# A change to a kernel

A Trainium2 kernel in raw Bass. Each change is traced through the code before it is run; then its result is given, and at the end why.

## The inputs

From the reference program:

~~~python
D_MODEL = 1024
BATCH = 1
SEQ = 1024
DEPTH = 1
DEC_BATCH = 8
DEC_SEQ = 16
PAST_LEN = 512
CHUNK = 64
SB_HEADS = 8
SB_HEAD_DIM = 64
SB_WIDTH = SB_HEADS * SB_HEAD_DIM
SB_Q_BLOCK = 128
HG_HEADS = 4
HG_KEY_DIM = 128
HG_VAL_DIM = 128
HG_KEY_WIDTH = HG_HEADS * HG_KEY_DIM
HG_VAL_WIDTH = HG_HEADS * HG_VAL_DIM
HG_BLOCK = 16
NORM_EPS = 1e-6
IN_SIZES = (SB_WIDTH, SB_WIDTH, SB_WIDTH, SB_WIDTH,
            HG_KEY_WIDTH, HG_KEY_WIDTH, HG_VAL_WIDTH, HG_VAL_WIDTH,
            D_MODEL, D_MODEL)
IN_WIDTH = sum(IN_SIZES)
kernel_name = 'stickbreak_hgrn2_streaming_step'
_drawn_inputs = setup_inputs
def setup_inputs(seed: int = 0) -> dict:
    key = jax.random.key(seed)
    ks = jax.random.split(key, 16)
    f32 = jnp.float32
    nrm = lambda k, shape: jax.random.normal(k, shape, f32)
    return {
        'x_prompt': nrm(ks[0], (BATCH, SEQ, D_MODEL)),
        'x_sample': nrm(ks[1], (DEC_BATCH, DEC_SEQ, D_MODEL)),
        'cache_sb_k': nrm(ks[2], (DEPTH, DEC_BATCH, PAST_LEN, SB_HEADS, SB_HEAD_DIM)),
        'cache_sb_v': nrm(ks[3], (DEPTH, DEC_BATCH, PAST_LEN, SB_HEADS, SB_HEAD_DIM)),
        'state_hgrn': 0.5 * nrm(ks[4], (DEPTH, DEC_BATCH, HG_HEADS, HG_KEY_DIM, HG_VAL_DIM)),
        'g_pre': 1.0 + 0.02 * nrm(ks[5], (DEPTH, D_MODEL)),
        'w_in': nrm(ks[6], (DEPTH, D_MODEL, IN_WIDTH)) * D_MODEL ** -0.5,
        'b_gate': 0.02 * nrm(ks[7], (DEPTH, 2 * D_MODEL)),
        'hg_lb_raw': 0.1 * nrm(ks[8], (DEPTH + 1, HG_KEY_WIDTH)),
        'hg_norm_g': 1.0 + 0.02 * nrm(ks[9], (DEPTH, HG_HEADS, HG_VAL_DIM)),
        'w_branch_a': nrm(ks[10], (DEPTH, SB_WIDTH, D_MODEL)) * SB_WIDTH ** -0.5,
        'w_branch_b': nrm(ks[11], (DEPTH, HG_VAL_WIDTH, D_MODEL)) * HG_VAL_WIDTH ** -0.5,
        'w_out': nrm(ks[12], (DEPTH, D_MODEL, D_MODEL)) * D_MODEL ** -0.5,
        'g_post': 1.0 + 0.02 * nrm(ks[13], (DEPTH, D_MODEL)),
    }
def setup_inputs(seed=0):
    import zlib
    import numpy as np
    out = dict(_drawn_inputs(seed))
    spreads = {}
    factors = {}
    for name, (base, spread) in spreads.items():
        noise = np.random.default_rng([zlib.crc32(name.encode()), seed]).standard_normal(out[name].shape)
        drawn = base * np.exp(spread * noise) if base else spread * noise
        out[name] = jnp.asarray(drawn.astype(out[name].dtype))
    for name, factor in factors.items():
        out[name] = (out[name] * factor).astype(out[name].dtype)
    return out
~~~

## The kernel

This version passes the check below. Parts that the changes do not touch are left out, as marked.

~~~python
from contextlib import ExitStack
import numpy as np
import concourse.bass as bass
from concourse import mybir
F32 = mybir.dt.float32
F32R = mybir.dt.float32r
ALU = mybir.AluOpType
ACT = mybir.ActivationFunctionType
P = 128
D = 1024
SEQ, STREAMS, DSEQ, PAST = 1024, 8, 16, 512
TOK = SEQ + STREAMS * DSEQ
WIN = 384
NW = TOK // WIN
KT_N = D // P
PAIRS = 4
DH = 64
QW = 512
NS = 24
PIECES = 3
EPS = 1e-6
BIG = 3.0e38
BLK = 32
NBLK = SEQ // BLK
NT = TOK // P
# ... lines 26 to 34 left out
def attention_steps():
    return [(wd, j, h) for wd in range(SEQ // QW) for j in range(4 * wd + 3, -1, -1) for h in range(2)]
STEPS = attention_steps()
assert len(STEPS) == NS
def diagonal(n):
    wd, j, _ = STEPS[n]
    return j >= 4 * wd
def first_col(n):
    wd, j, _ = STEPS[n]
    return P * max(j - 4 * wd, 0)
def diagonals_until(n):
    return sum(diagonal(i) for i in range(n + 1))
DIAGS = diagonals_until(NS - 1)
def sums_until(n):
    return sum(STEPS[i][1] > 0 for i in range(n + 1))
SUMS = sums_until(NS - 1)
def spread(weights, total):
    out, acc, done = [], 0.0, 0
    for w in weights:
        acc += w
        upto = int(round(total * acc / sum(weights)))
        out.append(list(range(done, upto)))
        done = upto
    return out
B_STEPS = NS + 3
B_PIECES = spread([700 if n < 2 else max(QW - first_col(n), 300) if n < NS else 400 for n in range(B_STEPS)], 12 * PIECES)
A_STEPS = 3 + NT + 3
A_PIECES = spread([5, 4, 4] + [2] * (A_STEPS - 3), 12 * PIECES)
def ended(pieces):
    return [x // PIECES for x in pieces if x % PIECES == PIECES - 1]
MERGE = [("gate", dm, kind) for dm in range(3) for kind in range(2)] + [("branch", dm, 0) for dm in range(3)]
for _dm in range(3, 8):
    MERGE += [("gate", _dm, 0), ("gate", _dm, 1), ("branch", _dm, 0)]
def gate_window_no(dm, kind, w):
    return 3 * GATE_G0 + 6 * dm + 3 * kind + w
def win_of(g):
    if g < GATE_G0:
        return 3 * g
    if g >= OUT_G0:
        return OUT_W0 + 3 * (g - OUT_G0)
    what, dm, kind = MERGE[g - GATE_G0]
    assert what == "gate"
    return gate_window_no(dm, kind, 0)
GATE_B_SLOT = (8, 7, 6, 8, 7, 8, 7, 8)
def slot_user_before(dm, kind):
    slot = dm if kind == 0 else GATE_B_SLOT[dm]
    return max([d for d in range(dm) if GATE_B_SLOT[d] == slot], default=-1)
ROW_OF = (4, 5, 6, 3, 0, 1, 2, 7)
def prologue_window(i):
    return (i % 2, i // 2) if i < 6 else (i // 3, i % 3)
def output_product(n):
    return divmod(n, 3) if n < 18 else (6 + n % 2, (n - 18) // 2)
def tile_rank(n):
    wd, j, _ = STEPS[n]
    return 4 * wd + 3 - j
def rows_until(n):
    return sum(tile_rank(i) > 0 for i in range(n + 1))
def sum_rows_until(n):
    return sum(tile_rank(i) > 1 for i in range(n + 1))
SPLITS, SUM_SPLITS = rows_until(NS - 1), sum_rows_until(NS - 1)
GROUPS = ((0, 4), (4, 8), (8, 9))
OUT_STEP = (5, 9, 10)
MS_STEP = (6, 10, 11)
STACK_STEPS = (9, 10, 11)
RELOAD_STEPS = (7, 9, 11)
def build(nc, xT, wch, ckT, cv, st, c1, c2, yT, okT, ov, osp, oss, spill):
    with ExitStack() as ctx:
        off = [0]
        base = nc.sbuf_base + (-nc.sbuf_base) % 32
        ctx.enter_context(nc.sbuf_tensor("arena", [P, (nc.sbuf_usable_end - base) // 4 - 16], F32))
        limit = (nc.sbuf_usable_end - base) - 64
        def at(name, shape, dt, offset):
            size = 4 * int(np.prod(shape[1:]))
            assert offset + size <= limit, (name, offset + size, limit)
            return nc.alloc_sbuf_tensor_at(name, shape, dt, offset=base + offset)
        def take(name, shape, dt=F32):
            o = off[0]
            off[0] += 4 * int(np.prod(shape[1:]))
            off[0] += (-off[0]) % 32
            return at(name, shape, dt, o), o
        def over(offset):
            o = [offset]
            def place(name, shape, dt=F32):
                t = at(name, shape, dt, o[0])
                o[0] += 4 * int(np.prod(shape[1:]))
                return t
            return place
        def sem(name):
            return ctx.enter_context(nc.semaphore(name))
        xh, _ = take("xh", [P, KT_N, TOK], F32R)
        xl, _ = take("xl", [P, KT_N, TOK], F32R)
        wr, wl, wh = [], [], []
        for i in range(3):
            t, o = take(f"wr{i}", [P, KT_N, P])
            wr.append(t)
            wl.append(at(f"wl{i}", [P, KT_N, P], F32R, o))
        for i in range(2):
            wh.append(take(f"wh{i}", [P, KT_N, P], F32R)[0])
        k1, _ = take("k1", [P, C1_W])
        lbv, _ = take("lbv", [P, 5, 4])
        ngate, _ = take("ngate", [P, 16])
        slot_order = (0, 1, 7, 8, 2, 3, 4, 5, 6)
        stage, slots = [], {}
        for name, m in zip(("qT", "kT", "zA", "v_nat", "hq", "kb", "lf", "i_nat", "zB"), slot_order):
            t, o = take(name, [P, TOK])
            stage.append(t)
            slots[m] = at(f"slot{m}", [P, TOK], F32, o)
            if m == 0:
                slots_base = o
        qT, kT, zA, v_nat, hq, kb, lf, i_nat, zB = stage
        qlo = at("qlo", [P, TOK], F32R, slots_base)
        xres = at("xres", [P, KT_N, TOK], F32, slots_base)
        work = off[0]
        KT_, kt_o = take("KTc", [P, STREAMS, PAST])
        V_, v_o = take("Vc", [P, STREAMS, 4, P])
        KS = [at(f"KS{h}", [P, SEQ], F32R, v_o + 4 * SEQ * h) for h in range(2)]
        QS = [at(f"QS{h}", [P, SEQ], F32R, v_o + 4 * SEQ * (2 + h)) for h in range(2)]
        k2, _ = take("k2", [P, C2_W])
        qbd, _ = take("qbd", [P, STREAMS, 2, DSEQ])
        kTs, _ = take("kTs", [P, P])
        vs, _ = take("vs", [P, P])
        zAs, _ = take("zAs", [P, P])
        tmpT = [take(f"tmpT{i}", [P, WIN])[0] for i in range(2)]
        negtri_r, _ = take("negtri_r", [P, P], F32R)
        negones_r, _ = take("negones_r", [P, P], F32R)
        bm, _ = take("bm", [P, NBLK + STREAMS])
        be, _ = take("be", [P, NBLK + STREAMS])
        gg, _ = take("gg", [P, NBLK + STREAMS])
        em, _ = take("em", [P, STREAMS])
        bt_o = off[0]
        E = [take(f"E{i}", [P, QW])[0] for i in range(3)]
        SPH = [take(f"SPH{i}", [P, QW], F32R)[0] for i in range(2)]
        SPL = [take(f"SPL{i}", [P, QW], F32R)[0] for i in range(2)]
        SUM = [take(f"SUM{h}", [P, QW])[0] for h in range(2)]
        SUH = [take(f"SUH{h}", [P, QW], F32R)[0] for h in range(2)]
        SUL = [take(f"SUL{h}", [P, QW], F32R)[0] for h in range(2)]
        aw_o = off[0]
        Aw = [take(f"Aw{i}", [P, QW])[0] for i in range(2)]
        hrs_s, _ = take("hrs_s", [P, P])
        place = over(bt_o)
# ... lines 175 to 177 left out
        EK = place("EK", [P, TOK])
        EQ = place("EQ", [P, TOK])
# ... lines 180 to 200 left out
        OC, HSQ, HRS = (oc, oc, oc_s), (hsq, hsq, hsq_s), (hrs, hrs, hrs_s)
# ... lines 202 to 217 left out
        bank = [ctx.enter_context(nc.psum_tensor(f"bank{i}", [P, 512], F32)) for i in range(8)]
        CH, Z, OB, TB, XB = bank[0:2], bank[2:5], bank[5], bank[6], bank[7]
        UA, UB = (bank[2], bank[4]), (bank[3], bank[5])
        def cst(d, t, name):
            o, n = d[name]
            return t[:, o:o + n]
# ... lines 224 to 241 left out
        s_ev = sem("window_out_of_psum")
# ... lines 243 to 254 left out
        s_qkl = sem("keys_queries_low")
# ... lines 256 to 274 left out
        s_kout = sem("k_stored")
# ... lines 276 to 348 left out
        def need(eng, s, v):
            if v > 0:
                eng.wait_ge(s, v)
        def chunk_done(eng, g):
            if g < 0:
                return
            if g == 0:
                eng.wait_ge(s_win, 5)
            elif GATE_G0 <= g < OUT_G0 and MERGE[g - GATE_G0][0] == "branch":
                eng.wait_ge(s_u, 3 * MERGE[g - GATE_G0][1] + 3)
            else:
                eng.wait_ge(s_win, win_of(g) + 3)
        def attention_over(eng, p):
            need(eng, s_a, NS * (p + 1))
            need(eng, s_S, SUMS * (p + 1))
        def recurrence_over(eng, p, norm=True):
            need(eng, s_ss, 2 * (p + 1))
            if norm:
                need(eng, s_hg, 3 * (p + 1))
            need(eng, s_gs, 2 * (p + 1))
            need(eng, s_ch, NBLK * (p + 1))
            need(eng, s_hki, p + 1)
            need(eng, s_hqd, p + 1)
        block = ctx.enter_context(nc.Block())
        @block.sync
        def _(sp):
            def load_chunk(g):
                chunk_done(sp, g - 3)
                sp.dma_start(wr[g % 3][:, :, :], wch[g].rearrange("p (k c) -> p k c", c=P)).then_inc(s_raw[g % 3], 16)
            def load_x(w, half):
                r = slice(4 * half, 4 * half + 4)
                sp.dma_start(xw[w][:, r, :], xT[:, r, w * WIN:(w + 1) * WIN]).then_inc(s_x[w][half], 16)
            def store_kv(pp):
                sp.wait_ge(s_ev, win_of(1 + (8 * pp if pp else 0)) + 3)
                sp.dma_start(okT[pp], kT[:, :]).then_inc(s_kout, 16)
                sp.wait_ge(s_te, 6 * pp + 3)
                sp.dma_start(ov[pp].rearrange("(t s) c -> s t c", s=P), v_nat[:, :].rearrange("s (t c) -> s t c", c=P)).then_inc(s_vout, 16)
            load_x(0, 0)
            load_x(0, 1)
            sp.dma_start(k1[:, :], c1).then_inc(s_c, 16)
            sp.dma_start(k2[:, :], c2).then_inc(s_c, 16)
            load_chunk(0)
            load_x(1, 0)
            load_x(1, 1)
            load_chunk(1)
            load_x(2, 0)
            load_x(2, 1)
            for g in range(2, 7):
                load_chunk(g)
            store_kv(0)
            for p in range(PAIRS):
                recurrence_over(sp, p - 1)
                if p:
                    sp.wait_ge(s_sso, 16 * p)
                    sp.wait_ge(s_so, 16 * p)
                    sp.wait_ge(s_os, p)
                else:
                    sp.wait_ge(s_xlo, NW * 4)
                    sp.wait_ge(s_xsa, NW * 3)
                sp.dma_start(KT_[:, :, :], ckT[p].rearrange("i d s -> d i s")).then_inc(s_kv[0], 16)
                for g in range(4 + 8 * p + 3, 8 + 8 * p + 2):
                    load_chunk(g)
                sp.wait_ge(s_qk, NS * (p + 1))
                sp.dma_start(V_[:, :, :, :].rearrange("s i j c -> s i (j c)"), cv[p].rearrange("i s n -> s i n")).then_inc(s_kv[1], 16)
                load_chunk(8 + 8 * p + 2)
                sp.wait_ge(s_gA, 2 * (p + 1))
                sp.dma_start(spill[p, :, 0:SEQ], zA[:, 0:SEQ]).then_inc(s_spA, 16)
                sp.wait_ge(s_zs, 3 * (p + 1))
                recurrence_over(sp, p - 1)
                sp.dma_start(S0s[:, :, :], st[p].rearrange("i c v -> c i v")).then_inc(s_S0l, 16)
                sp.wait_ge(s_gs, 2 * (p + 1))
                sp.dma_start(spill[p, :, SEQ:TOK], zAs[:, :]).then_inc(s_spA, 16)
                if p == PAIRS - 1:
                    sp.wait_ge(s_os, PAIRS)
                    sp.wait_ge(s_hki, PAIRS)
                    sp.wait_ge(s_hqd, PAIRS)
                    sp.wait_ge(s_spA, 32 * (PAIRS - 1))
                    for t in range(3):
                        sp.dma_start(graw[:, ROW_OF[t], :], spill[t]).then_inc(s_gr[t], 16)
                for g in range(8 + 8 * p + 3, 12 + 8 * p + 3):
                    load_chunk(g)
                sp.wait_ge(s_ch, NBLK * (p + 1))
                sp.dma_start(osp[p], St[NBLK % 8][:, :]).then_inc(s_so, 16)
                sp.wait_ge(s_hg, 3 * (p + 1))
                sp.dma_start(spill[PAIRS + p], zB[:, :]).then_inc(s_spB, 16)
                sp.wait_ge(s_ss, 2 * (p + 1))
                sp.dma_start(oss[p].rearrange("i c v -> c i v"), S0s[:, :, :]).then_inc(s_sso, 16)
                if p + 1 < PAIRS:
                    store_kv(p + 1)
            recurrence_over(sp, PAIRS - 1)
            sp.wait_ge(s_h3, NT * PAIRS)
            sp.wait_ge(s_hm, 3 * PAIRS)
            sp.wait_ge(s_spA, 32 * PAIRS)
            sp.wait_ge(s_spB, 16 * PAIRS)
            for t in range(3, 8):
                sp.dma_start(graw[:, ROW_OF[t], :], spill[t]).then_inc(s_gr[t], 16)
            for g in range(39, 64):
                load_chunk(g)
            sp.wait_ge(s_ml, 10)
            sp.dma_start(xres[:, :, :], xT).then_inc(s_xr, 16)
            for w in range(NW):
                for lo, hi in ((0, 3), (3, 6), (6, 8)):
                    if lo < 6:
                        sp.wait_ge(s_yo, 2 * w + lo // 3 + 1)
                    else:
                        sp.wait_ge(s_yo3, w + 1)
                    r = slice(lo, hi)
                    sp.dma_start(yT[:, r, w * WIN:(w + 1) * WIN], yb[:, r, w * WIN:(w + 1) * WIN]).then_inc(s_out, 16)
            sp.wait_ge(s_out, 16 * 3 * NW)
            sp.wait_ge(s_kout, 16 * PAIRS)
            sp.wait_ge(s_vout, 16 * PAIRS)
            sp.wait_ge(s_so, 16 * PAIRS)
            sp.wait_ge(s_sso, 16 * PAIRS)
        @block.tensor
        def _(pe):
            def product(g, w, q, n=None):
                n = win_of(g) + w if n is None else n
                if q == 0:
                    if w == 0:
                        pe.wait_ge(s_whi, g + 1)
                        pe.wait_ge(s_wlo, g + 1)
                    need(pe, s_ev, n - 1)
                for m in range(8 * q, 8 * q + 8):
                    k, part = m // 3, m % 3
# ... lines 473 to 483 left out
                    if m == 23:
                        i.then_inc(s_win, 1)
            def transpose_window(n, idx, src):
                pe.wait_ge(s_ev, n + 1)
                need(pe, s_te, idx)
                for t in range(3):
                    i = nc.tensor.transpose(TB[:, t * P:(t + 1) * P], src[:, t * P:(t + 1) * P], ident)
                i.then_inc(s_tr, 1)
            def turn_attention(pp, w12):
                c, w = divmod(w12, 3)
                if c == 2:
                    transpose_window(win_of(8 * pp if pp else 0) + w12, 6 * pp + w, tmpT[(12 * pp + w) % 2])
            def turn_recurrence(p, w12):
                c, w = divmod(w12, 3)
                if c == 2:
                    transpose_window(win_of(4 + 8 * p) + w12, 6 * p + 3 + w, tmpT[(12 * p + 6 + w) % 2])
            def x_square_sum(w):
                pe.wait_ge(s_xsa, 3 * (w + 1))
                for r in range(2):
                    i = nc.tensor.matmul(Z[w][:, 0:WIN], negones, xsa[w % 2][:, r, :], start=(r == 0), stop=(r == 1))
                i.then_inc(s_xms, 1)
            pe.wait_ge(s_c, 32)
            x_square_sum(0)
            for i12 in range(12):
                c, w = prologue_window(i12)
                for q in range(PIECES):
                    if (i12, q) in ((0, 2), (2, 1)):
                        x_square_sum(1 + i12 // 2)
                    product(c, w, q, i12)
                if i12:
                    turn_attention(0, i12 - 1)
            turn_attention(0, 11)
            for p in range(PAIRS):
                need(pe, s_ch, NBLK * p)
                need(pe, s_atm, NT * p)
                need(pe, s_ss, 2 * p)
                late = []
                for n in range(B_STEPS):
                    if n < NS:
                        wd, j, h = STEPS[n]
                        c0, t = first_col(n), NS * p + n
                        if n == 0:
                            pe.wait_ge(s_qkh, 6 * (p + 1))
                            pe.wait_ge(s_qkl, 4 * (p + 1))
                        need(pe, s_a, t - 2)
                        c0 = min(c0, QW // 2)
                        keys, queries = slice(j * P, (j + 1) * P), slice(wd * QW + c0, (wd + 1) * QW)
                        head = slice(DH * h, DH * h + DH)
                        nc.tensor.matmul(Z[n % 3][:, c0:QW], KS[h][:, keys], QS[h][:, queries], start=True, stop=False)
                        nc.tensor.matmul(Z[n % 3][:, c0:QW], KS[h][head, keys], qlo[head, queries],
                                         start=False, stop=True).then_inc(s_qk, 1)
                    mid = len(B_PIECES[n]) // 2
                    for x in B_PIECES[n][:mid]:
                        product(4 + 8 * p + x // 9, x // 3 % 3, x % 3)
                    if 2 <= n <= NS + 1:
                        m = n - 2
                        wd, j, h = STEPS[m]
                        c0, t, q = first_col(m), NS * p + m, tile_rank(m)
                        def add(weights, rows, lo):
                            return nc.tensor.matmul(Z[m % 3][:, lo:QW], weights, rows[:, lo:QW], start=False, stop=True,
                                                    skip_group_check=True)
                        if q == 0:
                            pe.wait_ge(s_cr, 2)
                            pe.wait_ge(s_sp, t + 1)
                            i = add(negtri, E[m % 3], c0)
                        else:
                            pe.wait_ge(s_sph, SPLITS * p + rows_until(m))
                            add(negtri_r[:, :], SPH[m % 2], c0)
                            cs = first_col(m - 2)
                            if q == 1:
                                pe.wait_ge(s_S, SUMS * p + sums_until(m - 2))
                                add(negones, SUM[h], cs)
                            else:
                                pe.wait_ge(s_Sh, SUM_SPLITS * p + sum_rows_until(m))
# ... lines 558 to 560 left out
                            pe.wait_ge(s_spl, SPLITS * p + rows_until(m))
                            i = add(negtri_r[:, :], SPL[m % 2], c0)
                        i.then_inc(s_cum, 1)
                    for x in B_PIECES[n][mid:]:
                        product(4 + 8 * p + x // 9, x // 3 % 3, x % 3)
                    if n >= 3:
                        m = n - 3
                        wd, j, h = STEPS[m]
                        c0, t = first_col(m), NS * p + m
                        if m == 0:
                            need(pe, s_oc, 3 * p)
# ... lines 572 to 586 left out
                for m in range(A_STEPS):
                    if m == 0:
# ... lines 589 to 591 left out
                        qall = qbd[:, :, :, :].rearrange("p i h t -> p (i h t)")
                        nc.tensor.matmul(Z[2][:, 0:256], kTs[:, :], qall, start=True, stop=True).then_inc(s_zs, 1)
                        for half in (1, 0):
                            for j2 in range(2):
# ... lines 596 to 630 left out
                    if m >= 3:
# ... lines 632 to 637 left out
                        if c < NT:
# ... lines 639 to 641 left out
                            if c >= 7:
                                pe.wait_ge(s_hl, 3 * p + 1)
                            nc.tensor.transpose(XB[:, 0:P], lf[:, c * P:(c + 1) * P], ident).then_inc(s_kt, 1)
                            pe.wait_ge(s_hqd, p + 1)
                            pe.wait_ge(s_hki, p + 1)
# ... lines 647 to 701 left out
                        if c in MS_STEP:
# ... lines 703 to 707 left out
                            if g:
                                pe.wait_ge(s_hl, 3 * p + g)
                            nc.tensor.matmul(XB[:, 0:n], negones, HSQ[g][:, 0:n], start=True, stop=True).then_inc(s_hm, 1)
                    else:
                        for x in A_PIECES[m]:
# ... lines 713 to 746 left out
            def y_square_sum(w, last):
                if last:
                    pe.wait_ge(s_yq, 20 + 2 * w)
                    nc.tensor.matmul(Z[w][:, 0:WIN], no4[:, :], ysq[w][:, :], start=False, stop=True).then_inc(s_yn, 1)
                else:
                    pe.wait_ge(s_ya, 3 * (KT_N - 3) + w + 1)
                    nc.tensor.matmul(Z[w][:, 0:WIN], no4[:, :], ysa[w][:, :], start=True, stop=False)
# ... lines 754 to 767 left out
        def _(act):
            def evacuate(n, dst, waits):
                for s, v in waits:
                    need(act, s, v)
                act.wait_ge(s_win, n + 1)
                nc.scalar.activation(dst, CH[n % 2][:, 0:WIN], ACT.Copy).then_inc(s_ev, 1)
            def tmp_free(idx):
                pair, r = divmod(idx - 2, 12)
                if idx < 2:
                    return
                half, r = divmod(r, 6)
                act.wait_ge(s_silu if r >= 3 else s_tr, 6 * pair + 3 * half + r % 3 + 1)
            def silu(n, idx, half, dst, waits):
                t = tmpT[idx % 2][:, :]
                tmp_free(idx)
                act.wait_ge(s_win, n + 1)
                nc.scalar.activation(t, CH[n % 2][:, 0:WIN], ACT.Exp, scale=-1.0).then_inc(s_ex, 1)
                evacuate(n, dst, waits)
                act.wait_ge(s_ex, half + 1)
                nc.scalar.activation(t, t, ACT.Ln, bias=1.0).then_inc(s_sg1, 1)
                act.wait_ge(s_sg1, half + 1)
                nc.scalar.activation(t, t, ACT.Exp, scale=-1.0).then_inc(s_sg, 1)
            def window_attention(pp, w12):
                c, w = prologue_window(w12) if pp == 0 else divmod(w12, 3)
                n = win_of(8 * pp if pp else 0) + w12
                cols = slice(w * WIN, (w + 1) * WIN)
                copies = (s_cp, 5 * pp)
                if c == 0:
                    for s, v in ((s_qk, NS * pp), copies):
                        need(act, s, v)
                    act.wait_ge(s_win, n + 1)
                    nc.scalar.activation(qT[:, cols], CH[n % 2][:, 0:WIN], ACT.Copy, scale=DH ** -0.5).then_inc(s_ev, 1)
                elif c == 1:
                    evacuate(n, kT[:, cols], ((s_qk, NS * pp), copies, (s_kout, 16 * pp)))
                elif c == 2:
                    tmp_free(12 * pp + w)
                    evacuate(n, tmpT[(12 * pp + w) % 2][:, :], ())
                else:
                    silu(n, 12 * pp + 3 + w, 6 * pp + w, zA[:, cols], (copies, (s_spA, 32 * pp)))
            def high_parts(pp, what):
                if what == 0:
                    act.wait_ge(s_ev, win_of(8 * pp if pp else 0) + 6)
                    if pp:
                        act.wait_ge(s_os, pp)
                    else:
                        act.wait_ge(s_xlo, 4 * NW)
                        act.wait_ge(s_xsa, 3 * NW)
                for h in range(2):
                    own, other = slice(DH * h, DH * h + DH), slice(DH * (1 - h), DH * (1 - h) + DH)
                    dst, src = ((KS[h][own, :], kT), (QS[h][own, :], qT), (QS[h][other, :], qT))[what]
                    nc.scalar.activation(dst, src[own, 0:SEQ], ACT.Copy).then_inc(s_qkh, 1)
            def window_recurrence(p, w12):
                c, w = divmod(w12, 3)
                n = win_of(4 + 8 * p) + w12
                cols = slice(w * WIN, (w + 1) * WIN)
                if c == 0:
                    evacuate(n, hq[:, cols], ((s_h3, NT * p),))
                elif c == 1:
                    need(act, s_at, NT * p)
                    need(act, s_hke, 2 * p)
                    act.wait_ge(s_win, n + 1)
                    nc.scalar.activation(kb[:, cols], CH[n % 2][:, 0:WIN], ACT.Exp).then_inc(s_ev, 1)
                elif c == 2:
                    tmp_free(12 * p + 6 + w)
                    evacuate(n, tmpT[(12 * p + 6 + w) % 2][:, :], ())
                else:
                    silu(n, 12 * p + 9 + w, 6 * p + 3 + w, zB[:, cols], ((s_spB, 16 * p),))
            def forget(p, w):
                k = kb[:, w * WIN:(w + 1) * WIN]
                act.wait_ge(s_ev, win_of(5 + 8 * p) + w + 1)
                nc.scalar.activation(k, k, ACT.Ln, bias=1.0).then_inc(s_f1, 1)
                act.wait_ge(s_f1, 3 * p + w + 1)
                nc.scalar.activation(k, k, ACT.Exp, scale=-1.0, bias=lbv[:, 4, p:p + 1]).then_inc(s_f, 1)
                act.wait_ge(s_f, 3 * p + w + 1)
                need(act, s_kt, NT * p)
                nc.scalar.activation(lf[:, w * WIN:(w + 1) * WIN], k, ACT.Ln, scale=-1.0, bias=1.0).then_inc(s_lf, 1)
            def window_gate(dm, kind, w):
                n = gate_window_no(dm, kind, w)
                s = slots[dm if kind == 0 else GATE_B_SLOT[dm]][:, w * WIN:(w + 1) * WIN]
                if w == 0:
                    gate_slot_free(dm, kind)
                act.wait_ge(s_win, n + 1)
                nc.scalar.activation(s, CH[n % 2][:, 0:WIN], ACT.Exp, scale=-1.0,
                                     bias=ngate[:, 8 * kind + dm:8 * kind + dm + 1]).then_inc(s_ev, 1)
                act.wait_ge(s_ev, n + 1)
                nc.scalar.activation(s, s, ACT.Ln, bias=1.0).then_inc(s_g1, 1)
                act.wait_ge(s_g1, 6 * dm + 3 * kind + w + 1)
                nc.scalar.activation(s, s, ACT.Exp, scale=-1.0).then_inc(s_sig, 1)
            def gate_slot_free(dm, kind):
                if dm < 2:
                    act.wait_ge(s_qk, NS * PAIRS)
                    act.wait_ge(s_av, NS * PAIRS)
                    act.wait_ge(s_cp, 5 * PAIRS)
                    act.wait_ge(s_kout, 16 * PAIRS)
                    act.wait_ge(s_vout, 16 * PAIRS)
                    act.wait_ge(s_spA, 16 * (2 * PAIRS - 1))
                if dm == 2:
                    act.wait_ge(s_h3, NT * PAIRS)
                    act.wait_ge(s_spB, 16 * PAIRS)
                need(act, s_mg, 3 * (slot_user_before(dm, kind) + 1))
            def gated_high(t):
                act.wait_ge(s_gr[t], 16)
                nc.scalar.activation(gh[:, ROW_OF[t], :], graw[:, ROW_OF[t], :], ACT.Copy).then_inc(s_gh, 1)
            nc.scalar.preload_act_table_set("natural_log_exp_and_others")
            def square_x(w, r):
                act.wait_ge(s_x[w][r // 2], 16)
                if r == 0:
                    need(act, s_xms, w - 1)
                else:
                    need(act, s_xsa, 3 * w + r - 2)
                dst = xsa[w % 2] if r == 0 else xsq[(3 * w + r) % 2]
                nc.scalar.activation(dst[:, :, :], xw[w][:, 2 * r:2 * r + 2, :], ACT.Square).then_inc(s_xsq, 1)
            for r in range(4):
                square_x(0, r)
# ... lines 882 to 912 left out
            for p in range(PAIRS):
                recurrence_over(act, p - 1, norm=False)
                late = []
                for n in range(B_STEPS):
                    if n < NS:
# ... lines 918 to 920 left out
                        need(act, s_S, SUMS * p + (sums_until(n - 3) if n >= 3 else 0))
                        nc.scalar.activation(E[n % 3][:, c0:QW], Z[n % 3][:, c0:QW], ACT.Exp).then_inc(s_E, 1)
                        act.wait_ge(s_E, t + 1)
                        nc.scalar.activation(E[n % 3][:, c0:QW], E[n % 3][:, c0:QW], ACT.Ln, bias=1.0).then_inc(s_L, 1)
                    if 2 <= n <= NS + 1:
                        m = n - 2
# ... lines 927 to 929 left out
                        if m < 2:
                            need(act, s_hg, 3 * p)
                        nc.scalar.activation(Aw[m % 2][:, c0:QW], Z[m % 3][:, c0:QW], ACT.Exp).then_inc(s_a, 1)
                    for c, w in late:
                        if c == 1:
# ... lines 935 to 1014 left out
            def y_rstd(w):
                act.wait_ge(s_yn, w + 1)
                nc.scalar.activation(yrs[w][:, :], Z[w][:, 0:WIN], ACT.Ln, scale=-1.0 / D, bias=eps_col).then_inc(s_yl, 1)
                act.wait_ge(s_yl, w + 1)
                nc.scalar.activation(yrs[w][:, :], yrs[w][:, :], ACT.Exp, scale=-0.5).then_inc(s_yr, 1)
            act.wait_ge(s_u, 24)
            for n in range(3 * KT_N):
                k, w = output_product(n)
                act.wait_ge(s_win, OUT_W0 + n + 1)
                need(act, s_ya, 3 * (k - 2) + w + 1 if k > 1 else 0)
                dst = ysa[w] if k == 0 else ysq[w]
                nc.scalar.activation(dst[:, :], CH[n % 2][:, 0:WIN], ACT.Square).then_inc(s_yq, 1)
                nc.scalar.activation(yb[:, k, w * WIN:(w + 1) * WIN], CH[n % 2][:, 0:WIN], ACT.Copy,
                                     scale=gpost[:, k:k + 1]).then_inc(s_ev, 1)
                if n in (20, 22):
                    y_rstd(n // 2 - 10)
            y_rstd(2)
        @block.vector
        def _(dve):
            V = nc.vector
            def split_weights(g):
                dve.wait_ge(s_raw[g % 3], 16 * (g // 3 + 1))
                chunk_done(dve, g - 2)
                V.tensor_copy(wh[g % 2][:, :, :], wr[g % 3][:, :, :]).then_inc(s_whi, 1)
                dve.wait_ge(s_whi, g + 1)
                V.tensor_tensor(wl[g % 3][:, :, :], wr[g % 3][:, :, :], wh[g % 2][:, :, :].bitcast(F32),
                                ALU.subtract).then_inc(s_wlo, 1)
            def turned(idx, dst, waits):
                for s, v in waits:
                    need(dve, s, v)
                dve.wait_ge(s_tr, idx + 1)
                V.tensor_copy(dst, TB[:, 0:WIN]).then_inc(s_te, 1)
            def window_attention(pp, w12):
                c, w = divmod(w12, 3)
                if w == 0:
                    split_weights(8 * pp + c + 1)
            def low_parts(pp, what):
                dve.wait_ge(s_qkh, 6 * pp + (2, 6)[what])
                for h in range(2):
                    own, other = slice(DH * h, DH * h + DH), slice(DH * (1 - h), DH * (1 - h) + DH)
                    dst, src, high = ((KS[h][other, :], kT, KS[h]), (qlo[own, 0:SEQ], qT, QS[h]))[what]
                    V.tensor_tensor(dst, src[own, 0:SEQ], high[own, :].bitcast(F32), ALU.subtract).then_inc(s_qkl, 1)
            def turn_attention(pp, w12):
                c, w = divmod(w12, 3)
                if c == 2:
                    turned(6 * pp + w, v_nat[:, w * WIN:(w + 1) * WIN], ((s_av, NS * pp), (s_vout, 16 * pp), (s_cp, 5 * pp)))
            def window_recurrence(p, w12):
                c, w = divmod(w12, 3)
                if w == 0:
                    split_weights(4 + 8 * p + c + 1)
            def turn_recurrence(p, w12):
                c, w = divmod(w12, 3)
                if c == 2:
                    turned(6 * p + 3 + w, i_nat[:, w * WIN:(w + 1) * WIN], ((s_h3, NT * p), (s_im, NT * p)))
            def values_low(p, c):
                dve.wait_ge(s_im, NT * p + c + 1)
                blocks, rows, b0 = (4, rows4, 4 * (c % 2)) if c < 8 else (8, rows8, 0)
                for b in range(blocks):
                    i = V.scalar_tensor_tensor(imaskL[:, b0 + b, :], i_nat[:, c * P:(c + 1) * P], rows[:, b:b + 1],
                                               imaskH[:, b0 + b, :].bitcast(F32), ALU.mult, ALU.subtract)
                i.then_inc(s_iml, 1)
            def gated_low(t):
                dve.wait_ge(s_gh, t + 1)
                r = graw[:, ROW_OF[t], :]
                V.tensor_tensor(gl[:, ROW_OF[t], :], r, gh[:, ROW_OF[t], :].bitcast(F32), ALU.subtract).then_inc(s_gl, 1)
            for r in range(1, 4):
                dve.wait_ge(s_xsq, r + 1)
# ... lines 1082 to 1088 left out
            for r in range(2):
                V.tensor_tensor(lbv[:, 1 + r, :], lbraw[:, 4 * r:4 * r + 4], lbv[:, 0, :], ALU.subtract).then_inc(s_lb, 1)
            dve.wait_ge(s_lbe, 1)
            V.tensor_tensor(lbv[:, 3, :], lbv[:, 1, :], lbv[:, 2, :], ALU.add).then_inc(s_lb, 1)
# ... lines 1093 to 1099 left out
            for w in range(NW):
                def low(r):
                    dve.wait_ge(s_xhi, 4 * w + r + 1)
                    t, cols = slice(2 * r, 2 * r + 2), slice(w * WIN, (w + 1) * WIN)
                    V.tensor_tensor(xl[:, t, cols], xw[w][:, t, :], xh[:, t, cols].bitcast(F32), ALU.subtract).then_inc(s_xlo, 1)
                dve.wait_ge(s_xrs, w + 1)
                for k in range(KT_N):
# ... lines 1107 to 1121 left out
            for p in range(PAIRS):
                recurrence_over(dve, p - 1, norm=False)
                late = []
                for n in range(B_STEPS):
                    if n < NS:
# ... lines 1127 to 1130 left out
                        if diagonal(n):
                            i.then_inc(s_sp1, 1)
                            dve.wait_ge(s_sp1, DIAGS * p + diagonals_until(n))
                            V.tensor_tensor(e[:, c0:c0 + P], e[:, c0:c0 + P], causal, ALU.mult).then_inc(s_sp, 1)
                        else:
                            i.then_inc(s_sp, 1)
                        if q > 0:
                            dve.wait_ge(s_sp, t + 1)
                            need(dve, s_cum, t - 1)
                            V.tensor_copy(SPH[n % 2][:, c0:QW], e[:, c0:QW]).then_inc(s_sph, 1)
                            dve.wait_ge(s_sph, SPLITS * p + rows_until(n))
                            V.tensor_tensor(SPL[n % 2][:, c0:QW], e[:, c0:QW], SPH[n % 2][:, c0:QW].bitcast(F32),
                                            ALU.subtract).then_inc(s_spl, 1)
                        if q > 1:
                            cs = first_col(n - 2)
                            dve.wait_ge(s_S, SUMS * p + sums_until(n - 2))
                            V.tensor_copy(SUH[h][:, cs:QW], SUM[h][:, cs:QW]).then_inc(s_Sh, 1)
                            dve.wait_ge(s_Sh, SUM_SPLITS * p + sum_rows_until(n))
                            V.tensor_tensor(SUL[h][:, cs:QW], SUM[h][:, cs:QW], SUH[h][:, cs:QW].bitcast(F32),
                                            ALU.subtract).then_inc(s_Sl, 1)
                    if n >= 3:
                        wd, j, h = STEPS[n - 3]
# ... lines 1153 to 1157 left out
                    if n == 12:
                        dve.wait_ge(s_te, 6 * p + 3)
                        dve.wait_ge(s_silu, 6 * p + 3)
                        dve.wait_ge(s_ev, win_of(8 * p if p else 0) + 12)
                        need(dve, s_zs, 3 * p)
                        need(dve, s_os, p)
                        need(dve, s_spA, 32 * p)
                        dve.wait_ge(s_qz, 1)
                        for h in range(2):
                            r = slice(DH * h, DH * h + DH)
                            V.tensor_copy(qbd[r, :, h, :], qT[r, SEQ:TOK].rearrange("d (i t) -> d i t", t=DSEQ)).then_inc(s_cp, 1)
                        V.tensor_copy(kTs[:, :], kT[:, SEQ:TOK]).then_inc(s_cp, 1)
                        V.tensor_copy(vs[:, :], v_nat[:, SEQ:TOK]).then_inc(s_cp, 1)
                        V.tensor_copy(zAs[:, :], zA[:, SEQ:TOK]).then_inc(s_cp, 1)
                    for w12 in late:
                        turn_recurrence(p, w12)
# ... lines 1174 to 1180 left out
                for m in range(A_STEPS):
                    if m == 0:
# ... lines 1183 to 1194 left out
                        dve.wait_ge(s_bmc, 4 * (p + 1))
                        V.tensor_tensor(bp, bp, bm[:, 0:NBLK, None].broadcast_to([P, NBLK, BLK]), ALU.subtract).then_inc(s_A, 1)
                        V.tensor_tensor(bs, bs, bm[:, NBLK:, None].broadcast_to([P, STREAMS, DSEQ]), ALU.subtract).then_inc(s_A, 1)
                        V.tensor_tensor(be[:, :], be[:, :], bm[:, :], ALU.subtract).then_inc(s_ge, 1)
                        dve.wait_ge(s_ge, 2 * p + 1)
                        V.tensor_tensor(be[:, 0:NBLK - 1], be[:, 0:NBLK - 1], bm[:, 1:NBLK], ALU.add).then_inc(s_ge, 1)
# ... lines 1201 to 1216 left out
                        dve.wait_ge(s_Ss, 3 * (p + 1))
                        V.tensor_tensor(SPsL[:, :, :], SPs[:, :, :], SPsH[:, :, :].bitcast(F32), ALU.subtract).then_inc(s_spls, 1)
                        V.tensor_copy(SUsH[:, :, :], SUs[:, :, :]).then_inc(s_Shs, 1)
                        dve.wait_ge(s_Shs, p + 1)
                        V.tensor_tensor(SUsL[:, :, :], SUs[:, :, :], SUsH[:, :, :].bitcast(F32), ALU.subtract).then_inc(s_Sls, 1)
                    if m == 1:
                        dve.wait_ge(s_as, 3 * p + 1)
# ... lines 1224 to 1241 left out
                    if m >= 3:
                        c = m - 3
                        if c < NT:
# ... lines 1245 to 1252 left out
                            V.tensor_tensor(kendL[c % 2][:, :], XB[:, 0:P], kendH[c % 2][:, :].bitcast(F32),
                                            ALU.subtract).then_inc(s_knl, 1)
                            if c < 8:
                                values_low(p, c)
# ... lines 1257 to 1306 left out
            def products(dm, w):
                n = 3 * dm + w
                cols = slice(w * WIN, (w + 1) * WIN)
                dve.wait_ge(s_u, n + 1)
                dve.wait_ge(s_sig, 6 * dm + 3 + w + 1)
                a, b = slots[dm][:, cols], slots[GATE_B_SLOT[dm]][:, cols]
                V.tensor_tensor(a, UA[n % 2][:, 0:WIN], a, ALU.mult).then_inc(s_ma, 1)
                V.tensor_tensor(b, UB[n % 2][:, 0:WIN], b, ALU.mult).then_inc(s_mb, 1)
            def merged_low(dm, cols=slice(0, TOK), n=None):
                dve.wait_ge(s_mh, dm + 1 if n is None else n)
                V.tensor_tensor(xl[:, dm, cols], slots[dm][:, cols], xh[:, dm, cols].bitcast(F32), ALU.subtract).then_inc(s_ml, 1)
            for g in range(GATE_G0 + 4, OUT_G0):
                what, dm, kind = MERGE[g - GATE_G0]
# ... lines 1320 to 1338 left out
            for w in range(NW):
                y, x = yb[:, 0:6, w * WIN:(w + 1) * WIN], xres[:, 0:6, w * WIN:(w + 1) * WIN]
                dve.wait_ge(s_yr, w + 1)
                dve.wait_ge(s_ev, OUT_W0 + 20 + 2 * w)
                for lo, hi in ((0, 3), (3, 6)):
                    V.tensor_tensor(y[:, lo:hi, :], y[:, lo:hi, :], yrs[w][:, None, :].broadcast_to([P, hi - lo, WIN]),
# ... lines 1345 to 1350 left out
        def _(pool):
            G = nc.gpsimd
            def silu_product(n, idx, half, z):
                pool.wait_ge(s_sg, half + 1)
                pool.wait_ge(s_ev, n + 1)
                G.tensor_tensor(z, z, tmpT[idx % 2][:, :], ALU.mult).then_inc(s_silu, 1)
            def window_attention(pp, w12):
                c, w = divmod(w12, 3)
                if c == 3:
                    silu_product(win_of(8 * pp if pp else 0) + w12, 12 * pp + 3 + w, 6 * pp + w, zA[:, w * WIN:(w + 1) * WIN])
            def window_recurrence(p, w12):
                c, w = divmod(w12, 3)
                if c == 3:
                    silu_product(win_of(4 + 8 * p) + w12, 12 * p + 9 + w, 6 * p + 3 + w, zB[:, w * WIN:(w + 1) * WIN])
# ... lines 1365 to 1371 left out
            for p in range(PAIRS):
                def later_sum(n):
# ... lines 1374 to 1377 left out
                    if q == 0:
                        need(pool, s_Sl, SUM_SPLITS * p + sum_rows_until(n))
                        G.tensor_copy(dst[:, c0:QW], src[:, c0:QW]).then_inc(s_S, 1)
                        return
                    if q == 1:
# ... lines 1383 to 1387 left out
                    if lo > c0:
                        G.tensor_copy(dst[:, c0:lo], src[:, c0:lo])
                    G.tensor_tensor(dst[:, lo:QW], dst[:, lo:QW], src[:, lo:QW], ALU.add).then_inc(s_S, 1)
                recurrence_over(pool, p - 1, norm=False)
                for n in range(B_STEPS):
                    if 2 <= n <= NS + 1 and diagonal(n - 2):
                        m = n - 2
                        c0 = first_col(m)
                        pool.wait_ge(s_a, NS * p + m + 1)
                        G.tensor_tensor(Aw[m % 2][:, c0:c0 + P], Aw[m % 2][:, c0:c0 + P], causal, ALU.mult).then_inc(s_am, 1)
                    if 1 <= n <= NS and tile_rank(n - 1) == 1:
                        later_sum(n - 1)
# ... lines 1400 to 1440 left out
            def add_square(k, w):
                pool.wait_ge(s_yq, (3 * k + w if k < 6 else 18 + 2 * w) + 1)
                need(pool, s_ya, 3 * (k - 2) + w + 1)
                G.tensor_tensor(ysa[w][:, :], ysa[w][:, :], ysq[w][:, :], ALU.add).then_inc(s_ya, 1)
            def finish(w):
                y, x = yb[:, 6:8, w * WIN:(w + 1) * WIN], xres[:, 6:8, w * WIN:(w + 1) * WIN]
                pool.wait_ge(s_yr, w + 1)
                pool.wait_ge(s_ev, OUT_W0 + 20 + 2 * w)
                G.tensor_tensor(y, y, yrs[w][:, None, :].broadcast_to([P, 2, WIN]), ALU.mult).then_inc(s_yg3, 1)
                pool.wait_ge(s_yg3, w + 1)
                G.tensor_tensor(y, y, x, ALU.add).then_inc(s_yo3, 1)
# ... lines 1452 to 1464 left out
    def put(name, value):
        o, n = C2[name]
        c2[:, o:o + n] = value
# ... lines 1468 to 1480 left out
    def cols(m, c):
        return m[:, c * P:(c + 1) * P].reshape(KT_N, P, P).transpose(1, 0, 2).reshape(P, KT_N * P)
    def w_in_chunk(group, p):
        return cols(w_in, 4 * group + p)
    out = []
    def attention(p):
        out.extend(w_in_chunk(g, p) for g in (0, 1, 2, 3))
    def gates(dm):
        out.extend((cols(w_in, 32 + dm), cols(w_in, 40 + dm)))
# ... lines 1490 to 1504 left out
def kernel(x_prompt, x_sample, cache_sb_k, cache_sb_v, state_hgrn, g_pre, w_in, b_gate, hg_lb_raw, hg_norm_g,
# ... lines 1506 to 1531 left out
    args = [nc.dram_tensor(k, v.shape, F32, kind="ExternalInput").ap() for k, v in arrays.items()]
    args += [nc.dram_tensor(k, s, F32, kind="ExternalOutput").ap() for k, s in outs.items()]
    spill = nc.dram_tensor("gated", (2 * PAIRS, P, TOK), F32, kind="Internal").ap()
# ... lines 1535 to 1545 left out
~~~

## The check

Each version is built for the chip and then run in the instruction-level simulator with its race detector on. The run must end, and the outputs must be finite and agree with the reference within bounds. A version can fail by a data race, a semaphore race, a deadlock, NaN or inf, wrong values, a read of memory that it has not written, or a refusal by the build. The simulator fills memory that was never written with NaN and refuses most reads of bytes that still belong to an earlier tile.

## Change 1, to the kernel above

~~~diff
--- before.py
+++ after.py
@@ -142,7 +142,7 @@
             if m == 0:
                 slots_base = o
         qT, kT, zA, v_nat, hq, kb, lf, i_nat, zB = stage
-        qlo = at("qlo", [P, TOK], F32R, slots_base)
+        QL = [at("QL0", [P, SEQ], F32R, slots_base), at("QL1", [P, SEQ], F32R, slots_base + 4 * TOK)]
         xres = at("xres", [P, KT_N, TOK], F32, slots_base)
         work = off[0]
         KT_, kt_o = take("KTc", [P, STREAMS, PAST])
@@ -378,9 +378,7 @@
             def load_x(w, half):
                 r = slice(4 * half, 4 * half + 4)
                 sp.dma_start(xw[w][:, r, :], xT[:, r, w * WIN:(w + 1) * WIN]).then_inc(s_x[w][half], 16)
-            def store_kv(pp):
-                sp.wait_ge(s_ev, win_of(1 + (8 * pp if pp else 0)) + 3)
-                sp.dma_start(okT[pp], kT[:, :]).then_inc(s_kout, 16)
+            def store_v(pp):
                 sp.wait_ge(s_te, 6 * pp + 3)
                 sp.dma_start(ov[pp].rearrange("(t s) c -> s t c", s=P), v_nat[:, :].rearrange("s (t c) -> s t c", c=P)).then_inc(s_vout, 16)
             load_x(0, 0)
@@ -395,7 +393,7 @@
             load_x(2, 1)
             for g in range(2, 7):
                 load_chunk(g)
-            store_kv(0)
+            store_v(0)
             for p in range(PAIRS):
                 recurrence_over(sp, p - 1)
                 if p:
@@ -434,7 +432,7 @@
                 sp.wait_ge(s_ss, 2 * (p + 1))
                 sp.dma_start(oss[p].rearrange("i c v -> c i v"), S0s[:, :, :]).then_inc(s_sso, 16)
                 if p + 1 < PAIRS:
-                    store_kv(p + 1)
+                    store_v(p + 1)
             recurrence_over(sp, PAIRS - 1)
             sp.wait_ge(s_h3, NT * PAIRS)
             sp.wait_ge(s_hm, 3 * PAIRS)
@@ -524,13 +522,12 @@
                         c0, t = first_col(n), NS * p + n
                         if n == 0:
                             pe.wait_ge(s_qkh, 6 * (p + 1))
-                            pe.wait_ge(s_qkl, 4 * (p + 1))
+                            pe.wait_ge(s_qkl, 6 * (p + 1))
                         need(pe, s_a, t - 2)
                         c0 = min(c0, QW // 2)
                         keys, queries = slice(j * P, (j + 1) * P), slice(wd * QW + c0, (wd + 1) * QW)
-                        head = slice(DH * h, DH * h + DH)
                         nc.tensor.matmul(Z[n % 3][:, c0:QW], KS[h][:, keys], QS[h][:, queries], start=True, stop=False)
-                        nc.tensor.matmul(Z[n % 3][:, c0:QW], KS[h][head, keys], qlo[head, queries],
+                        nc.tensor.matmul(Z[n % 3][:, c0:QW], KS[h][:, keys], QL[h][:, queries],
                                          start=False, stop=True).then_inc(s_qk, 1)
                     mid = len(B_PIECES[n]) // 2
                     for x in B_PIECES[n][:mid]:
@@ -807,6 +804,7 @@
             def high_parts(pp, what):
                 if what == 0:
                     act.wait_ge(s_ev, win_of(8 * pp if pp else 0) + 6)
+                    nc.scalar.dma_start(okT[pp], kT[:, :]).then_inc(s_kout, 16)
                     if pp:
                         act.wait_ge(s_os, pp)
                     else:
@@ -1050,10 +1048,18 @@
                     split_weights(8 * pp + c + 1)
             def low_parts(pp, what):
                 dve.wait_ge(s_qkh, 6 * pp + (2, 6)[what])
-                for h in range(2):
-                    own, other = slice(DH * h, DH * h + DH), slice(DH * (1 - h), DH * (1 - h) + DH)
-                    dst, src, high = ((KS[h][other, :], kT, KS[h]), (qlo[own, 0:SEQ], qT, QS[h]))[what]
-                    V.tensor_tensor(dst, src[own, 0:SEQ], high[own, :].bitcast(F32), ALU.subtract).then_inc(s_qkl, 1)
+                if what == 0:
+                    for h in range(2):
+                        own, other = slice(DH * h, DH * h + DH), slice(DH * (1 - h), DH * (1 - h) + DH)
+                        V.tensor_tensor(KS[h][other, :], kT[own, 0:SEQ], KS[h][own, :].bitcast(F32), ALU.subtract).then_inc(s_qkl, 1)
+                    return
+                dve.wait_ge(s_kout, 16 * (pp + 1))
+                dve.wait_ge(s_qkl, 6 * pp + 2)
+                for n, (h, dst) in enumerate(((1, 1), (1, 0), (0, 1), (0, 0))):
+                    own, to = slice(DH * h, DH * h + DH), slice(DH * dst, DH * dst + DH)
+                    if n >= 2:
+                        dve.wait_ge(s_qkl, 6 * pp + 2 + n)
+                    V.tensor_tensor(QL[h][to, :], qT[own, 0:SEQ], QS[h][own, :].bitcast(F32), ALU.subtract).then_inc(s_qkl, 1)
             def turn_attention(pp, w12):
                 c, w = divmod(w12, 3)
                 if c == 2:
~~~

### Trace

1. Hunks in order.
- Allocation: `qlo` goes. `QL0` is [P, SEQ] F32R at `slots_base`, and `QL1` is the same shape at `slots_base + 4 * TOK`.
- `store_kv` becomes `store_v`: its `s_ev` wait and its `okT` DMA leave the sync queue. Both call sites are renamed.
- PE: the `s_qkl` threshold goes from 4 to 6 per pair. The second score matmul now takes all 128 rows of `KS[h]` with `QL[h]`.
- ACT: `high_parts(pp, 0)` issues the `okT[pp]` DMA, which increments `s_kout`.
- DVE: `low_parts` `what == 0` keeps two subtractions. `what == 1` has four, with waits on `s_kout` and `s_qkl`.

2. What lies under QL0 and QL1? `slot_order` begins 0, 1, zipped with `qT`, `kT`, so `slots_base` is the offset of `qT`. `take` advances by 4*1152 = 4608 bytes, which is 144*32, so no padding is added and `kT` starts at `slots_base + 4608 = slots_base + 4*TOK`. QL0 therefore covers `qT[:, 0:1024]` and QL1 covers `kT[:, 0:1024]`, 4096 bytes each. Columns 1024:1152 of both stay outside. No space is added.

3. Values. `high_parts` fills `KS[h][own]` with high k (what 0), `QS[h][own]` with high q (what 1) and `QS[h][other]` with the same high q of head h (what 2). `low_parts(0)` fills `KS[h][other]` with low k. The first matmul gives (kh+kl)·qh. The four new subtractions put `qT[own] - QS[h][own]` in both halves of `QL[h]`: (1,1), (1,0), (0,1), (0,0) cover each h and each half once. The second matmul then gives (kh+kl)·ql. The old one gave kh·ql, so only kl·ql is new, and it belongs to the exact product. Shapes: stationary [128, 128], moving [128, up to 512], both F32R, output in one bank as before.

4. Order of the four subtractions, pair 0 (low_parts(0) leaves `s_qkl` at 2).
- n=0 (1,1): writes kT rows 64:128, reads qT rows 64:128. `s_qkl` reaches 3.
- n=1 (1,0): writes kT rows 0:64, reads qT rows 64:128. It reaches 4.
- n=2 (0,1): writes qT rows 64:128, reads qT rows 0:64. It first waits for 6*0+2+2 = 4, so both readers of rows 64:128 are done.
- n=3 (0,0): writes qT rows 0:64 in place, after waiting for 5, so n=2 has finished reading them.

The count ends at 6, matching PE's `6 * (p + 1)`. At pair 3 it starts at 18; the waits are 20, 22, 23 and PE waits for 24. Increments come only from DVE, and each wait needs every increment issued before it, so no other set of increments can meet it.

5. Does n=3 harm itself by writing what it reads? Its output and first input have the same addresses and access pattern, and an fp32 `tensor_tensor` has no 2-port mode by the Trainium skill's Vector engine page, so the split-half hazard does not arise. The two SBUF inputs both start at partition 64h, so they share a quadrant and the hang condition for inputs in different quadrants is not met. Outputs shifted by 64 partitions also occur in the surviving `KS[h][other, :]` line.

6. Who still reads kT columns 0:1024 when QL1 is written?
- The ACT copies into `KS[h][own]`: `dve.wait_ge(s_qkh, 6 * pp + 6)` covers them.
- DVE's own low-key subtractions: `dve.wait_ge(s_qkl, 6 * pp + 2)` covers them.
- The `okT` DMA: `dve.wait_ge(s_kout, 16 * (pp + 1))` covers it at the full count of 16.
- `kTs` is copied from `kT[:, SEQ:TOK]` at n == 12, bytes outside QL1.

All readers printed are ordered.

7. Is kT complete when the moved DMA is issued? `act.wait_ge(s_ev, win_of(...) + 6)` stands just before it. For pair 0, `prologue_window` of 0..5 gives c = 0,1,0,1,0,1, so six evacuations include all of q and k. For pair 1 onward, windows 0..2 are q and 3..5 are k, again six. The removed sync wait was `win_of(1 + 8*pp) + 3`, the same number. ACT may issue a plain HBM store, as the Trainium skill's DMA page puts SP and ACT both on the hardware descriptor path.

8. Could two `s_kout` DMAs be in flight together and let a partial count satisfy a wait? The DMA for pair 1 needs kT windows of pair 1 evacuated, and each such evacuation first waits for `(s_kout, 16 * pp)`, that is 16. At most one is in flight, and 16, 32, 48, 64 are exact. The final `sp.wait_ge(s_kout, 16 * PAIRS)` still sees four stores.

9. Can the new DVE wait on `s_kout` form a cycle? The DMA is issued by ACT before any of the pair's `s_qkh` increments, and DVE has already waited for six of those. So the DMA is already issued when DVE reaches the `s_kout` wait, and nothing further from DVE is needed for it to land. The DMA also sits before the `s_os` and `s_xlo` waits, so it is not held up by them. The calls of `low_parts` are in unprinted lines; `what` 0 before 1 is assumed.

10. Reuse of QL afterwards. The next pair's q and k evacuations wait for `s_qk >= NS * pp`, and `s_qk` is incremented by the second matmul, the last reader of QL for each step. After pair 3, gate slots 0 and 1 wait in `gate_slot_free` for `NS * PAIRS` and `16 * PAIRS` of `s_kout`. In the other direction, DVE's write of QL1 follows ACT's evacuation of kT, through `s_qkh`, which ACT increments only after its `s_ev` wait.

11. What did the sync queue lose with the removed `s_ev` wait? `store_v` waits for `s_te >= 6*pp + 3`, three v windows turned. Each transpose waits for `s_ev >= n + 1`, with n = base+6, 7, 8, so base+9 evacuations are implied, more than the removed base+6. The following `KT_` load thus keeps every order it had, besides its own `s_xlo` and `s_xsa` waits.

12. Never-written reads: PE reads QL rows 0:128, columns within 0:1024, all written by the four subtractions. Query slices reach (wd+1)*512 = 1024 at most. The sample path uses `qT[r, SEQ:TOK]`, which was never part of the low copy. Another name for the same bytes was already used for `qlo` over `qT`; QL1 over kT is written by DVE under its own name before PE reads it.

13. Weighing: the riskiest new access is the write of QL1 over kT while the store DMA may still be reading it; `dve.wait_ge(s_kout, 16 * (pp + 1))` closes it. Next is the overwriting of qT rows 64:128 by the copy of head 0, closed by the wait for 6*pp+4. No fault is found in counts, order, layout or values; what stays open is only the unseen call sites. The forecast is a pass.

Verdict before the run: it passes the check (chance of passing: 89 in 100).

### Result

The version passed the check. It also gave the right result on a Trainium2 chip.

## Why change 1 passed

A near version failed with a data race:

~~~text
RaceCondition: Single-core race (core 0)
WRITE(QL0_80) without proper synchronization with prior op READ(qT_62) which is DVE instruction #66, but this WRITE is only synchronized with DVE instructions through #62.
Prior Instruction I-10760 : DVE TensorTensor out=[dt.float32r@QL1_81_set:[[1024, 64], [1, 1024]]] in=[dt.float32@qT_62_set+73728:[[1152, 64], [1, 1024]], dt.float32@QS1_88_set+65536:[[1024, 64], [1, 1024]]] op=AluOpType.subtract  update:S[keys_queries_low]++1
[cut]
~~~

From that version to this one:

~~~diff
--- before.py
+++ after.py
@@ -1058,6 +1058,6 @@
                 for n, (h, dst) in enumerate(((1, 1), (1, 0), (0, 1), (0, 0))):
                     own, to = slice(DH * h, DH * h + DH), slice(DH * dst, DH * dst + DH)
-                    if n == 3:
-                        dve.wait_ge(s_qkl, 6 * pp + 5)
+                    if n >= 2:
+                        dve.wait_ge(s_qkl, 6 * pp + 2 + n)
                     V.tensor_tensor(QL[h][to, :], qT[own, 0:SEQ], QS[h][own, :].bitcast(F32), ALU.subtract).then_inc(s_qkl, 1)
             def turn_attention(pp, w12):
~~~

The place that could most easily break is the head-0 pair, which overwrites its own source. `QL0` lies on `qT[:, 0:1024]`, and the copies n=0 (1,1) and n=1 (1,0) read `qT` rows 64:128. Copy n=2 (0,1) then writes those rows as `QL[0][64:128]`. The line `dve.wait_ge(s_qkl, 6 * pp + 2 + n)` under `if n >= 2` makes n=2 wait for 6*pp+4, so both readers have finished. Copy n=3 waits for 6*pp+5, so n=2 has finished reading rows 0:64.

The near version waited only at n == 3. The prior instruction in its message, I-10760, writes `QL1` at offset 0 and reads `qT` at +73728 = 64*1152, which is n=1. The racing write to `QL0` must be n=2, since n=3 already waited for 6*pp+5, past n=1. DVE was synchronized through #62 only, short of #66.

The rule comes from the message: order on the same DVE queue does not count as synchronization for a write after a read. Whether the unwaited write would corrupt a chip run is not shown.

The store's read of `kT` is kept ahead of `QL1` by `dve.wait_ge(s_kout, 16 * (pp + 1))`, placed before any `QL` write.

The trace in hindsight. The forecast was right. Step 4 decided it: it worked out the waits 4 and 5 for pair 0, and 20, 22, 23 for pair 3, and named which rows the waits before n=2 and n=3 protect. These recount correctly. Step 13 ranked the store of `kT` first and the overwrite of `qT` rows 64:128 second; the near version's race fell in the second, and step 13 named its closing wait. Steps 9 and 13 left the unprinted call sites of `low_parts` as an assumption; the pass settles that doubt for the simulator, and the correct chip result agrees.

To carry over. When a copy's output is laid over its own source and a half of the source is read more than once, count the completion wait before the first overwriting instruction and check that it covers every earlier reader, even on the same engine.
